# A change to a kernel

A Trainium2 kernel in Tile. Each change is traced through the code before it is run; then its result is given, and at the end why.

## The inputs

From the reference program:

~~~python
D_MODEL = 1024
BATCH = 1
SEQ = 512
DEPTH = 1
D_MIX = D_MODEL
SB_HEADS = 8
SB_HEAD_DIM = 64
SB_WIDTH = SB_HEADS * SB_HEAD_DIM
RW_HEADS = 8
RW_HEAD_DIM = 64
RW_WIDTH = RW_HEADS * RW_HEAD_DIM
LORA_W = 64
LORA_A = 64
LORA_G = 128
RW_IN = 3 * RW_WIDTH + LORA_W + LORA_A + LORA_G
SB_IN = 3 * SB_WIDTH
N_IN = SB_IN + RW_IN
Q_BLOCK = 128
N_GROUPS = 4
EXPERTS_PER_GROUP = 8
N_EXPERTS = N_GROUPS * EXPERTS_PER_GROUP
TOP_K_IN_GROUP = 2
D_EXPERT = 256
RMS_EPS = 1e-6
GN_EPS = 64e-5
HEAD_DIM = 64
A_Q_HEADS = 8
A_KV_HEADS = 2
A_WINDOW = 128
B_GROUPS = ((128, 1), (512, 4), (2048, 16))
B_HEADS_PER_GROUP = 8
A_WIDTH = A_Q_HEADS * HEAD_DIM
B_WIDTH = B_HEADS_PER_GROUP * HEAD_DIM
N_BRANCHES = 2
N_BUCKETS = 32
MAX_DISTANCE = 1024
REL_HEADS = A_Q_HEADS + len(B_GROUPS) * B_HEADS_PER_GROUP
IN_WIDTH = sum(PROJ_SIZES)
EPS = 1e-6
NEG_INF = -1e30
_drawn_inputs = setup_inputs
def setup_inputs(seed=0):
    out = dict(first_inputs(seed))
    for name, value in second_inputs(seed + 1).items():
        if name != "x":
            out[name + "_2"] = value
    return out
def setup_inputs(seed=0):
    import zlib
    import numpy as np
    out = dict(_drawn_inputs(seed))
    spreads = {}
    factors = {'sb_out_g': 3.172,
     'rw_w2': 4.104,
     'rw_a0': 3.041,
     'rw_k_k': 3.72,
     'rw_k_a': 4.116,
     'rw_ln_w': 3.579,
     'rw_ln_b': 4.055,
     'router_grp_b': 6.473,
     'router_exp_b': 5.078,
     'final_norm_g': 2.838,
     'norm_gain_2': 8.0,
     'q_norm_a_2': 8.0,
     'k_norm_a_2': 8.0,
     'q_norm_b_2': 8.0,
     'k_norm_b_2': 8.0,
     'sink_a_2': 8.0,
     'b_merge_2': 8.0}
    for name, (base, spread) in spreads.items():
        noise = np.random.default_rng([zlib.crc32(name.encode()), seed]).standard_normal(out[name].shape)
        drawn = base * np.exp(spread * noise) if base else spread * noise
        out[name] = jnp.asarray(drawn.astype(out[name].dtype))
    for name, factor in factors.items():
        out[name] = (out[name] * factor).astype(out[name].dtype)
    return out
~~~

## The kernel

This version passes the check below. Parts that the changes do not touch are left out, as marked.

~~~python
import math
from contextlib import ExitStack
import numpy as np
import concourse.bass as bass
import concourse.tile as tile
from concourse import mybir
from concourse.masks import make_identity
F = mybir.dt.float32
R = mybir.dt.float32r
BF = mybir.dt.bfloat16
I32 = mybir.dt.int32
AF = mybir.ActivationFunctionType
OP = mybir.AluOpType
# ... lines 14 to 16 left out
S, D = 512, 1024
NT = S // 128
KD = D // 128
# ... lines 20 to 32 left out
CST = {}
# ... lines 34 to 38 left out
BIAS = [(128, 128, 384, 1, 1, 0), (64, 64, 256, 1, 1, 512), (64, 0, 128, 4, 1, 896), (64, 0, 128, 4, 4, 1152)]
# ... lines 40 to 42 left out
    for hw, off, width, stride, dil, c0 in BIAS:
# ... lines 44 to 54 left out
ROWS = {}
# ... lines 56 to 62 left out
def make_consts():
    c = np.zeros((128, CST_W), np.float32)
    def put(n, a):
        c0, w = CST[n]
        c[:a.shape[0], c0:c0 + w] = a
# ... lines 68 to 89 left out
    tok = np.stack([np.broadcast_to(128 * np.arange(4)[None, :] - 512, (128, 4)), np.broadcast_to(q[:, None], (128, 4))], 2)
# ... lines 91 to 99 left out
    for n, (_, k) in ROWS.items():
# ... lines 101 to 149 left out
class K:
# ... lines 151 to 161 left out
    def split(self, src, hi, lo, scale=None):
        nc = self.nc
        if scale is None:
            i = nc.scalar.activation(hi, src, AF.Copy)
            j = nc.vector.tensor_tensor(lo, src, hi.bitcast(F), op=OP.subtract)
        else:
            i = nc.scalar.activation(hi, src, AF.Copy, scale=scale)
            j = nc.vector.scalar_tensor_tensor(lo, src, scale, hi.bitcast(F), op0=OP.mult, op1=OP.subtract)
        return i.ins, j.ins
    def mm3(self, out, lh, ll, rh, rl, first, last):
        mm = self.nc.tensor.matmul
        mm(out, lh, rh, start=first, stop=False)
        mm(out, lh, rl, start=False, stop=False)
        mm(out, ll, rh, start=False, stop=last)
# ... lines 176 to 186 left out
        self.DR = self.pool("dram", space=DRAM)
    def consts(self, pool, first, last):
        c0, c1 = CST[first][0], CST[last][0] + CST[last][1]
# ... lines 190 to 196 left out
    def pc(self, n, j):
        r0, k = ROWS[n]
        return self.par[:, r0 + j:r0 + j + 1]
    def pa(self, name="pa"):
        return self.PS.tile([128, 512], F, name=name, tag="pa", bufs=2)
    def pb(self, name="pb"):
        return self.PS.tile([128, 512], F, name=name, tag="pb", bufs=2)
    def p1(self, name, tag):
        return self.PS.tile([128, 512], F, name=name, tag=tag, bufs=1)
    def bias_vectors(self, el):
# ... lines 207 to 210 left out
        self.vec = self.DR.tile([32, NVEC], F, name="vec")
        for c0 in range(0, NVEC, 512):
            n = min(512, NVEC - c0)
            oh = el("oh")
            nc.gpsimd.dma_start(oh[0:33, 0:n], a["buckets"][:, c0:c0 + n])
# ... lines 216 to 218 left out
            nc.scalar.activation(nv[0:32, 0:n], ps[0:32, 0:n], AF.Copy, scale=-1.0)
            nc.gpsimd.dma_start(self.vec[:, c0:c0 + n], nv[0:32, 0:n])
    def rsqrt(self, out, ss, scale, eps):
        nc = self.nc
        nc.vector.tensor_scalar(out, ss, scale, eps, op0=OP.mult, op1=OP.add)
# ... lines 224 to 229 left out
    def phase1(self):
        nc, a = self.nc, self.a
        tt, ts, stt = nc.vector.tensor_tensor, nc.vector.tensor_scalar, nc.vector.scalar_tensor_tensor
# ... lines 233 to 235 left out
        one = lambda name, shape, dt=F, **kw: self.t(P1, name, shape, dt, **kw)
# ... lines 237 to 241 left out
        def wsplit(src, shape, w=None):
            if w is None:
                w = wload(src, shape)
            wh, wl = (one(n, list(shape), R, tag="wx", bufs=4) for n in ("wh", "wl"))
            self.split(w, wh, wl)
            return wh, wl
        def dense(jobs):
            nxt = jobs[0][0]()
            for j, (_, run) in enumerate(jobs):
                cur = nxt
                nxt = jobs[j + 1][0]() if j + 1 < len(jobs) else None
                yield from run(*cur)
        def fm(j, sink):
            def run(wh, wl):
                ps = self.p1("u", ("pw", "so")[j - 2]) if j in (2, 3) else self.pa("u")
                for k in range(KD):
                    self.mm3(ps, wh[:, k, :], wl[:, k, :], xh(k), xl(k), k == 0, k == KD - 1)
                    if k == 3:
                        yield 2.6
                sink(ps)
                yield 2.6
            return lambda: wsplit(a["wi"][j], (128, KD, 128)), run
        PA = self.PA = self.tc.alloc_tile_pool(name="p1a", bufs=1, side="right", reuse_waits="tile")
        a_ = lambda name, shape, dt=F, **kw: self.t(PA, name, shape, dt, **kw)
# ... lines 266 to 269 left out
        vs = self.t(self.RG, "vs", [128, NT, 512], tag="ew4")
        pcd = a_("pcd", [128, 4, NCH])
        nb = [a_("nb", [4, 512], bufs=2) for _ in range(2)]
        PB = self.tc.alloc_tile_pool(name="p1b", bufs=1, side="right", reuse_waits="tile")
        PE = self.tc.alloc_tile_pool(name="p1e", bufs=1, side="right", reuse_waits="tile")
        e_ = lambda name, shape, dt=F, **kw: self.t(PE, name, shape, dt, **kw)
        el = lambda name, shape=(128, 512), dt=F: e_(name, list(shape), dt, tag="el", bufs=EL)
# ... lines 277 to 282 left out
        w0 = wload(a["wi"][0], (128, KD, 128))
        for k in range(1, KD // 2):
            xload(k)
        ps = self.pb("prow")
        nc.tensor.transpose(ps[:, :NROWS], rows, eye[:NROWS, :NROWS])
        par = nc.vector.tensor_copy(self.par, ps[:, :NROWS])
        r0, n = ROWS["shift_mu"]
        ts(self.omu, self.par[:, r0:r0 + n], -1.0, 1.0, op0=OP.mult, op1=OP.add)
        r0, n = ROWS["rw_k_a"]
        omka = a_("omka", [128, n])
        ts(omka, self.par[:, r0:r0 + n], -1.0, 1.0, op0=OP.mult, op1=OP.add)
        ones = el("ones", [128, 128])
        nc.gpsimd.memset(ones, 1.0)
        sa = [el("sa") for _ in range(2)]
        with self.tc.issue_after(par.ins):
            first = wsplit(None, (128, KD, 128), w0)
            for k in range(KD):
                x = xT[k // 4][:, k % 4, :]
                self.tc.keep_in_program_order(nc.scalar.activation(xh(k), x, AF.Copy, scale=self.pc("norm_mix_g", k)))
                stt(xl(k), x, self.pc("norm_mix_g", k), xh(k).bitcast(F), op0=OP.mult, op1=OP.subtract)
# ... lines 303 to 312 left out
        def norm():
# ... lines 314 to 323 left out
            nc.scalar.activation(rsb, rsp, AF.Copy)
# ... lines 325 to 333 left out
        for p in range(4):
            ts(hrk[:, p, :], hind[:, p % 2, :], self.pc("rw_r_k", p), None, op0=OP.mult)
# ... lines 336 to 338 left out
        def lerp(ps, j, out, view=lambda z: z):
# ... lines 340 to 343 left out
            nc.scalar.activation(y, u[:, 1:513], AF.Copy, scale=self.omu[:, j:j + 1])
            stt(out, view(u[:, 0:512]), self.pc("shift_mu", j), view(y), op0=OP.mult, op1=OP.add)
        late_bonus = []
        def rw_dense(hf):
# ... lines 348 to 358 left out
            def key(j):
                def f(ps):
                    p = 2 * hf + j
                    lerp(ps, 4 + p, kt[j])
                    if j == 1:
                        for q in range(2):
                            sq[q] = el("sq")
                            nc.scalar.activation(sq[q], kt[q], AF.Square, scale=self.pc("rw_k_k", 2 * hf + q))
# ... lines 367 to 388 left out
            def elem(p, j):
# ... lines 390 to 395 left out
                nc.scalar.activation(sg, yw, AF.Sigmoid, bias=self.pc("rw_w0", p))
                al = el("al")
                nc.scalar.activation(al, ya, AF.Sigmoid, bias=self.pc("rw_a0", p))
# ... lines 399 to 403 left out
                def decay(sgn):
                    dd = el("dd", [128, NCH, 65])
                    nc.gpsimd.memset(dd[:, :, 0:1], 0.0)
                    nc.scalar.activation(dd[:, :, 1:65], ch(sg), AF.Exp, scale=sgn * CDEC)
# ... lines 408 to 414 left out
                stt(kk, k, self.pc("rw_k_k", p), rnb, op0=OP.mult, op1=OP.mult)
# ... lines 416 to 418 left out
                gt(kk, al, kk, op=OP.mult)
                tt(bk[p][:, :, 0:64], Pi[:, :, 1:65], ch(kk), op=OP.mult)
                nc.scalar.activation(al, al, AF.Identity, scale=self.pc("rw_k_a", p), bias=omka[:, p:p + 1])
                gt(al, al, k, op=OP.mult)
                gt(bk[p][:, :, 64:128], Pi[:, :, 1:65], ch(al), op=OP.mult)
                gt(k, r, al, op=OP.mult)
# ... lines 425 to 429 left out
            late_bonus.append(bonus)
# ... lines 431 to 436 left out
        def rwkv(hf, states=iter(()), gate=iter(())):
            rw_ = lambda name, shape, dt=F, **kw: self.t(PB, name, shape, dt, **kw)
# ... lines 439 to 441 left out
            tiles = {}
# ... lines 443 to 455 left out
            def inverse():
# ... lines 457 to 463 left out
                for b in range(2):
                    bs = slice(32 * b, 32 * b + 32)
# ... lines 466 to 470 left out
                nc.scalar.activation(X8[64:128, 0:1024], X8[0:64, 0:1024], AF.Copy)
# ... lines 472 to 480 left out
                nc.scalar.activation(fv[:, :, 0, :], TT[0:64], AF.Copy)
# ... lines 482 to 486 left out
                tiles["T"] = T2.rearrange("p (a c h) t -> p a c h t", a=2, h=2)
                yield CR[hf][1]
            def front_a(p):
                W = self.t(self.RG, "W", [128, NCH, 2, 128], tag=f"ew{1 + 2 * (p % 2)}")
                tiles[p] = [bk[p], W]
                for c4 in range(2):
# ... lines 493 to 495 left out
                    nc.scalar.activation(bk[p][:, c4 * 4:c4 * 4 + 4, :], ps.rearrange("p (c t) -> p c t", t=128), AF.Copy)
# ... lines 497 to 501 left out
                    nc.scalar.activation(W[0:64, c4 * 4:c4 * 4 + 4, :, 0:64], pqv[0:64], AF.Copy)
                    nc.scalar.activation(W[64:128, c4 * 4:c4 * 4 + 4, :, 64:128], pqv[64:128], AF.Copy)
# ... lines 504 to 509 left out
                for h in range(2):
                    nc.scalar.activation(W[0:64, :, h, 64:128], ps[64 * h:64 * h + 64, :].rearrange("p (c t) -> p c t", t=64), AF.Copy)
                    yield CR[hf][2]
            def front_b(p):
                pp = p % 2
                BK, W = tiles[p]
                T = tiles["T"][:, pp]
# ... lines 517 to 531 left out
                for c4 in range(2):
# ... lines 533 to 537 left out
                    for h in range(2):
# ... lines 539 to 542 left out
                        else:
                            nc.scalar.activation(wv, pv, AF.Copy, scale=-1.0)
# ... lines 545 to 547 left out
                for c in range(NCH):
                    for h in range(2):
                        hs = slice(64 * h, 64 * h + 64)
# ... lines 551 to 554 left out
                for c in range(NCH):
                    for h in range(2):
                        hs = slice(64 * h, 64 * h + 64)
# ... lines 558 to 564 left out
                tiles[p] += [Rt, Mt, bv]
                yield CR[hf][3]
                if p % 2:
                    self.half = hf + 1
            def chain(p):
                pp = p % 2
                BK, W, Rt, Mt, _ = tiles[p]
# ... lines 572 to 574 left out
                for c in range(NCH):
                    if c < NCH - 1:
                        for h in range(2):
                            hs = slice(64 * h, 64 * h + 64)
# ... lines 579 to 582 left out
                    for h in range(2):
                        hs = slice(64 * h, 64 * h + 64)
# ... lines 585 to 589 left out
            def rest(p, po):
                pp = p % 2
                O = dd_("O", [128, NCH, 64])
                nc.scalar.activation(O, po.rearrange("p (c t) -> p c t", t=64), AF.Copy)
# ... lines 594 to 604 left out
                bv = tiles[p][4]
# ... lines 606 to 608 left out
                for c in range(NCH):
                    for h in range(2):
                        hs = slice(64 * h, 64 * h + 64)
                        nc.tensor.matmul(ps[hs, c * 64:(c + 1) * 64], O[hs, c, :], eye[hs, hs], start=True, stop=True)
                y = rw_("zo", [128, 512], bufs=4)
                ts(y, ps, self.pc("rw_ln_w", p), self.pc("rw_ln_b", p), op0=OP.mult, op1=OP.add)
# ... lines 615 to 622 left out
            def whole(p):
                po = yield from chain(p)
                yield from rest(p, po)
            p0, p1 = pr2
            yield from blend((chunks(p0), 1), (states, SW[0]))
            if hf == 0:
                late_bonus.pop()()
            yield from blend((chunks(p1), 1), (gate, SW[1]))
            yield from blend((inverse(), SW[2]), (front_a(p0), SW[3]))
            yield from blend((front_b(p0), SW[4]), (front_a(p1), SW[3]))
            yield from blend((front_b(p1), SW[4]), (whole(p0), SW[5]))
            tails[hf] = p1, chain(p1), rest
        sb_ = lambda name, shape, dt=F, **kw: self.t(SB, name, shape, dt, **kw)
# ... lines 636 to 639 left out
        def vjob(c, kh, st):
            def run(wh, wl):
                if kh == 0:
                    st[c] = [self.pa("v") for _ in range(2)]
                for i in range(NT):
                    ps = st[c][i // 2][:, (i % 2) * 256:(i % 2) * 256 + 256]
                    for k in range(4):
                        t0 = slice(i * 128, (i + 1) * 128)
                        self.mm3(ps, xh(4 * kh + k)[:, t0], xl(4 * kh + k)[:, t0], wh[:, k, :], wl[:, k, :],
                                 kh == 0 and k == 0 and i % 2 == 0, kh == 1 and k == 3 and i % 2 == 1)
                    if i % 2:
                        for m in (i - 1, i) if kh else ():
                            nc.scalar.activation(vs[:, m, c * 256:(c + 1) * 256], st[c][i // 2][:, (m % 2) * 256:(m % 2) * 256 + 256],
                                                 AF.Copy, scale=rs[:, m:m + 1])
                        yield 2.6
            return lambda: wsplit(a["wv"][c, kh], (128, 4, 256)), run
        oT, turn = [None] * 4, []
        def sb(p):
# ... lines 658 to 660 left out
            def s0(i, h):
                N = 128 * (i + 1)
                hs = slice(64 * h, 64 * h + 64)
# ... lines 664 to 666 left out
                nc.scalar.activation(sm[:, 0:N], pz[:, 0:N], AF.Sigmoid, scale=-0.125)
                sp = s2_("sp")
                nc.scalar.activation(sp[:, 0:N], pz[:, 0:N], AF.Sigmoid, scale=0.125)
# ... lines 670 to 678 left out
            def s1(i, h):
# ... lines 680 to 685 left out
                nc.scalar.activation(wt[:, 0:N], pw[:, 0:N], AF.Copy)
                st[i, h] = wt
            def s2(i, h):
# ... lines 689 to 691 left out
                o = slice((2 * i + h) * 64, (2 * i + h) * 64 + 64)
                c0 = (2 * p + h) * 64
                for b in range(i + 1):
                    nc.tensor.matmul(po[:, o], wt[:, b * 128:(b + 1) * 128], vs[:, b, c0:c0 + 64], start=(b == 0), stop=(b == i))
            def fin0():
                on = s2_("on")
                nc.scalar.activation(on, st["o"], AF.Copy)
# ... lines 699 to 706 left out
            def fin1():
# ... lines 708 to 711 left out
                nc.scalar.activation(oT[p], ps, AF.Copy, scale=self.pc("sb_out_g", p))
                self.dump(f"osb{p}", oT[p])
            n = len(inst)
            for j in range(n + 2):
                if j == 2 and turn:
                    turn.pop()()
                if j < n:
                    s0(*inst[j])
                if 0 <= j - 1 < n:
                    s1(*inst[j - 1])
# ... lines 722 to 725 left out
            turn.append(fin1)
# ... lines 727 to 729 left out
        def parts(r):
            for k in range(K0[r], K0[r] + 2):
                self.split(zo[k - 4] if k > 3 else oT[k], oh(2 * r + k - K0[r]), ol(2 * r + k - K0[r]))
        def wo_first():
            nonlocal oh, ol, acc
            oh, ol = self.halves("oh", "ol")
            while self.half < 2:
# ... lines 737 to 742 left out
            yield from dense([wo_rows(r, c) for r in range(2) for c in range(2)])
        def wo_mm(i, r, w):
            ps = self.pa("wo")
            t0 = slice(i * 128, (i + 1) * 128)
            for k in range(2):
                self.mm3(ps, oh(2 * r + k)[:, t0], ol(2 * r + k)[:, t0], w[0][:, k, :], w[1][:, k, :], k == 0, k == 1)
# ... lines 749 to 751 left out
        def wo_rows(r, c):
            def run(*w):
                for i in range(NT):
                    o = acc[i // 2][:, i % 2, c * 512:(c + 1) * 512]
                    tt(o, o, wo_mm(i, r, w), op=OP.add)
                    yield 1.3
            return wo_load(r, c), run
        def wo_last():
            def run(*w0):
                w = [w0, wo_load(3, 1)()]
                late = []
                for i, c in ((0, 0), (1, 0), (0, 1), (1, 1), (2, 0), (2, 1), (3, 0), (3, 1)):
                    o = slice(c * 512, (c + 1) * 512)
                    tt(self.h[:, i, o], acc[i // 2][:, i % 2, o], wo_mm(i, 3, w[c]), op=OP.add)
                    for g in late:
                        next(g, None)
                    if c:
                        late.append(self.route(i, xn[i], one))
                        next(late[-1])
                    yield 1.3
                for g in late:
                    for _ in g:
                        pass
            return wo_load(3, 0), run
        def run(g):
            for _ in g:
                pass
        def mixing():
            yield from rwkv(0)
            po = []
            def states():
                po.append((yield from tails[0][1]))
            def gate():
                p, _, rest = tails[0]
                yield from rest(p, po[0])
            yield from rwkv(1, states(), gate())
            p, c, rest = tails[1]
            z = yield from c
            yield from rest(p, z)
        def filler():
            nonlocal SB, qk
            vst = {}
            yield from dense([vjob(c, kh, vst) for c in range(2) for kh in range(2)])
            yield from dense(rw_dense(1))
# ... lines 796 to 799 left out
            while self.half < 1:
                yield 0.0
            qk = self.t(self.LG, "qk", [128, 4, 512], tag="ew14"), one("qk", [128, 4, 512], tag="rb", bufs=2)
            for p in range(5):
                gens = []
                if p < 4:
                    gens.append((dense([fm(14 + 2 * p + j, sink_qk(2 * p + j)) for j in range(2)]), SW[6]))
                if p:
                    gens.append((sb(p - 1), SW[7]))
                if p == 4:
                    gens.append((wo_first(), SW[8]))
                yield from blend(*gens)
        SB = qk = None
        self.half = 0
        for n, _ in enumerate(dense(rw_dense(0))):
# ... lines 815 to 819 left out
        run(mix(mixing(), fill))
        run(fill)
        turn.pop()()
# ... lines 823 to 830 left out
        for n, _ in enumerate(dense([wo_rows(2, c) for c in range(2)] + [wo_last()])):
            if n == 4:
                self.router_weights()
            if n > 1 and self.nload < 14:
                self.load()
        self.dump("h1", self.h, lambda d: d.rearrange("(i p) f -> p i f", p=128))
        P1.release()
    def experts(self):
        nc, a = self.nc, self.a
        E = self.E = self.tc.alloc_tile_pool(name="p2a", bufs=1, side="right", reuse_waits="tile")
        e_ = lambda name, shape, dt=F: self.t(E, name, shape, dt)
# ... lines 842 to 846 left out
        self.xr = self.DR.tile([512, 1024], F, name="xr")
# ... lines 848 to 855 left out
        r0, _ = ROWS["norm_ffn_g"]
        self.router_weights = lambda: nc.vector.tensor_tensor(rw, rw, self.par[:, r0:r0 + 8, None].to_broadcast([128, 8, 36]), op=OP.mult)
    def ring(self):
        self.LG = self.tc.alloc_tile_pool(name="ringl", bufs=1, reuse_waits="tile")
        self.RG = self.tc.alloc_tile_pool(name="ringr", bufs=1, side="right", reuse_waits="tile")
# ... lines 861 to 873 left out
    def load(self, n=1):
        for _ in range(n):
            m = self.nload
            if m >= 96:
                return
            q, r = m // 6, m % 6
            nm, e = "gud"[r // 2], 2 * q + r % 2
            src, c = {"g": ("exp_w_gate", 8), "u": ("exp_w_up", 8), "d": ("exp_w_down", 2)}[nm]
            w = self.slot([128, c, 2048 // c], F, f"e{nm}{e}")
            self.nc.sync.dma_start(w, self.a[src][0][e].rearrange("(p c) f -> p c f", c=c))
            self.EW[nm, e] = w
# ... lines 885 to 903 left out
    def phase2(self):
# ... lines 905 to 907 left out
        t = lambda name, shape, dt=F, **kw: self.t(P, name, shape, dt, **kw)
        tt, ts, red = nc.vector.tensor_tensor, nc.vector.tensor_scalar, nc.vector.tensor_reduce
        stt = nc.vector.scalar_tensor_tensor
        self.load(16 - self.nload)
# ... lines 912 to 936 left out
        tt(eg, lg, b3(gm, 4), op=OP.subtract)
# ... lines 938 to 952 left out
        tt(e2, m2, m1, op=OP.subtract)
# ... lines 954 to 966 left out
        tok = self.c("tok").rearrange("p (i v) -> p i v", v=2)
        for j in range(2):
            for v in range(2):
                nc.gpsimd.tensor_tensor(meta[:, j, :, :, v, :], Mk[:, j], tok[:, :, v, None, None].to_broadcast([128, NT, 2, 16]), op=OP.mult)
# ... lines 971 to 1012 left out
        tt(ok, self.rest, w, op=OP.mult)
        tt(tmp, Mv, ok[:, :, :, None].to_broadcast([128, 2, NT, 32]), op=OP.mult)
        tt(cmb, tmp[:, 0], tmp[:, 1], op=OP.add)
        self.cmbd = self.DR.tile([32, 512], F, name="cmbd")
# ... lines 1017 to 1036 left out
        with self.tc.issue_after(self.cmb_out):
            self.load(ER - self.nload)
        P = self.tc.alloc_tile_pool(name="p2f", bufs=1, reuse_waits="tile")
        io = self.c("io512")
        def ffn_up(q):
# ... lines 1042 to 1051 left out
            for n, c0 in (("g", 0), ("u", 256)):
                for c in range(8):
                    for k in range(2):
                        es = slice(64 * k, 64 * k + 64)
                        nc.tensor.matmul(ph[es, c0:c0 + 256], xt[:, c, es], EW[n, 2 * q + k][:, c, :], start=(c == 0), stop=(c == 7))
            hm = t("hm", [128, 2, 128], bufs=HB)
            g, u = (ph[:, c0:c0 + 256].rearrange("p (q c) -> p c q", c=2) for c0 in (0, 256))
# ... lines 1059 to 1062 left out
        def ffn_down(q, hm):
# ... lines 1064 to 1067 left out
            nc.scalar.activation(hT, pT[:, 0:256].rearrange("p (c s) -> p c s", c=2), AF.Copy)
            yh = t("yh", [128, 1024], R, bufs=2)
            yl = t("yl", [128, 1024], R, bufs=2)
            for hf in range(2):
                pd = self.p1("pd", "po" if hf else "pst")
                for c in range(2):
                    for k in range(2):
                        es = slice(64 * k, 64 * k + 64)
                        nc.tensor.matmul(pd[es, :], hT[:, c, es], EW["d", 2 * q + k][:, c, hf * 512:(hf + 1) * 512],
                                         start=(c == 0), stop=(c == 1))
                o = slice(hf * 512, (hf + 1) * 512)
                self.split(pd, yh[:, o], yl[:, o], tb[:, q, 1:2])
# ... lines 1080 to 1082 left out
        def combine(ys, after=None):
# ... lines 1084 to 1096 left out
        def ahead():
            e_ = lambda name, dt=F: self.slot([128, 2, D], dt, name, True)
# ... lines 1099 to 1101 left out
            for kh in range(2):
                self.pin = self.split(w[:, 4 * kh:4 * kh + 4, :], hv[0][:, kh], hv[1][:, kh])
# ... lines 1104 to 1109 left out
            self.x2d = self.DR.tile([512, 1024], F, name="x2d")
            self.st3 = self.t(self.E, "st3", [128, 4, NT])
        def last(i):
            if i == 0:
                e_ = lambda name, dt=F: self.slot([128, 2, D], dt, name, True)
                self.junk = [e_("junk") for _ in range(2)]
# ... lines 1116 to 1118 left out
            s0, s1, r0, r = (self.st3[:, k, i:i + 1] for k in range(4))
            nc.scalar.activation(junk, h, AF.Square, accum_out=s0)
            if i == 0:
                nc.gpsimd.tensor_tensor(junk, h, self.fg, op=OP.mult)
                nc.scalar.activation(junk, junk, AF.Square, accum_out=s1)
            else:
                nc.vector.tensor_tensor_reduce(junk, junk, self.fg2, 1.0, 0.0, op0=OP.mult, op1=OP.add, accum_out=s1)
            ts(r, s0, 1e-6 / D, 1e-12, op0=OP.mult, op1=OP.add)
            stt(r, s1, 1.0 / D, r, op0=OP.mult, op1=OP.add)
# ... lines 1128 to 1130 left out
        for q in range(17):
# ... lines 1132 to 1137 left out
            if q:
                with ExitStack() as x:
# ... lines 1140 to 1142 left out
                    ys.append(ffn_down(q - 1, up))
                self.load(6)
# ... lines 1145 to 1150 left out
    def overflow(self):
        nc, a, tc = self.nc, self.a, self.tc
        tt = nc.vector.tensor_tensor
        n = nc.values_load(self.nrest[0:1, 0:1], min_val=0, max_val=1024)
        with tc.If(n > 0):
            P = tc.alloc_tile_pool(name="po", bufs=1, side="right")
            t = lambda name, shape, dt=F, **kw: self.t(P, name, shape, dt, **kw)
            gf = t("gfo", [128, 8])
            nc.sync.dma_start(gf, a["norm_ffn_g"][0].rearrange("(p c) -> p c", c=8))
            for i0 in (0, 2):
                xT = t("xTo", [128, 8, 256])
                for i in range(2):
                    xn = t("xno", [128, 8, 128], tag="W", bufs=2)
                    nc.sync.dma_start(xn.rearrange("p c q -> p (c q)"), self.xr[(i0 + i) * 128:(i0 + i + 1) * 128, :])
                    for c in range(8):
                        ps = self.pb("xTop")
                        nc.tensor.transpose(ps[:, 0:128], xn[:, c, :], self.ident)
                        nc.scalar.activation(xT[:, c, i * 128:(i + 1) * 128], ps[:, 0:128], AF.Copy, scale=gf[:, c:c + 1])
                with tc.For_i(0, 32, 1) as e:
# ... lines 1170 to 1177 left out
                    ph = [self.pa("guo") for _ in range(2)]
# ... lines 1179 to 1185 left out
                    for i in range(2):
                        hm = t("hmo", [128, 2, 128])
                        g, u = (ph[i][:, c0:c0 + 256].rearrange("p (q c) -> p c q", c=2) for c0 in (0, 256))
# ... lines 1189 to 1194 left out
                        nc.scalar.activation(hT[:, i], pT[:, 0:256].rearrange("p (c s) -> p c s", c=2), AF.Copy)
                    wd = [W("exp_w_down", 1, h) for h in range(2)]
                    for i in range(2):
                        for hf in range(2):
# ... lines 1199 to 1201 left out
                            hv = self.h[:, i0 + i, hf * 512:(hf + 1) * 512]
                            nc.vector.scalar_tensor_tensor(hv, pd, cc[:, i0 + i:i0 + i + 1], hv, op0=OP.mult, op1=OP.add)
            P.release()
    def phase3(self):
        nc, a = self.nc, self.a
        tt, ts, red = nc.vector.tensor_tensor, nc.vector.tensor_scalar, nc.vector.tensor_reduce
        P = self.tc.alloc_tile_pool(name="p3", bufs=1, reuse_waits="tile")
        t = lambda name, shape, dt=F, **kw: self.t(P, name, shape, dt, **kw)
        eye = self.ident
        gpar = t("gpar", [128, 2])
        for j, n in enumerate(("q_norm_a_2", "q_norm_b_2")):
            ts(gpar[:, j:j + 1], self.pc(n, 0), -0.125, None, op0=OP.mult)
# ... lines 1214 to 1219 left out
        def load(src, kd=KD):
            w = t("w3", [128, kd, 256], tag="wr", bufs=2)
            nc.sync.dma_start(w, src)
            return w
        ahead = load(a["w2"][1])
        gg = t("gg", [128, KD])
        r0, r1 = ROWS["final_norm_g"][0], ROWS["norm_gain_2"][0]
        tt(gg, self.par[:, r0:r0 + KD], self.par[:, r1:r1 + KD], op=OP.mult)
        ah = t("ah", [128, KD, S], R)
        al = t("al", [128, KD, S], R)
        def turn(k, i0, n):
            ps = self.pb("x3T")
            for j in range(n):
# ... lines 1233 to 1252 stand in the diff
                else:
                    wh, wl = wx("wh3", [128, 4, 256]), wx("wl3", [128, 4, 256])
                    self.split(w[:, 4 * kh:4 * kh + 4, :], wh, wl)
                if kh == 0:
                    ps = [self.pa("tm") for _ in range(2)]
                for i in range(NT):
# ... lines 1259 to 1274 stand in the diff
                self.split(w[:, :, j * 128:(j + 1) * 128], wh, wl)
                ps = self.pa("fm")
                for k in range(kd):
# ... lines 1278 to 1284 stand in the diff
                sq = t("qsq", [128, 256], bufs=2)
                nc.scalar.activation(sq, ps, AF.Square)
# ... lines 1287 to 1295 stand in the diff
                for j, (raw, ss, h) in enumerate(pair):
                    tt(sc[:, :, 64 * j:64 * j + 64], raw[:, :, 64 * h:64 * h + 64],
                       ss[:, :, h:h + 1].to_broadcast([128, NT, 64]), op=OP.mult)
# ... lines 1299 to 1305 stand in the diff
            pend = None
            for sec, post in steps:
                n, it = 0, iter(())
                g, r = sec, None
                while True:
                    try:
                        next(g)
                    except StopIteration as e:
                        r = e.value
                        break
                    yield
                    n += 1
                    if n == 2 and pend is not None:
                        yield from pend
                        pend = None
                if pend is not None:
                    yield from pend
                pend = post(r) if post else None
            if pend is not None:
                for _ in range(wait):
                    yield
                yield from pend
        def scores(qt, kt, segs, bias, Pt, nm, sm, init):
            pz = [self.pb("az") for _ in range(2)]
            off = 0
            loc = []
            for (i, k0, k1, n) in segs:
                for j in range(2):
                    rows = slice(64 * j, 64 * j + 64)
                    nc.tensor.matmul(pz[j][:, off:off + k1 - k0], qt[rows, i * 128:(i + 1) * 128], kt[rows, k0:k1], start=True, stop=True)
                loc.append((i, k0, k1, n, off))
# ... lines 1337 to 1342 left out
            for (i, k0, k1, n, o) in loc:
                N = k1 - k0
                for j in range(2):
                    nc.scalar.activation(Pt[:, n, j, 0:N], Pt[:, n, j, 0:N], AF.Exp, bias=nm[:, n, j:j + 1], scale=-1.0,
                                         accum_out=sm[:, n, j:j + 1])
        def bias_half(g, heads):
            hw, off, W, stride, dil, c0 = BIAS[g]
# ... lines 1350 to 1352 left out
            for h0, n in heads:
                nc.gpsimd.dma_start(b[:, at:at + n, :], bass.AP(tensor=v.tensor, offset=v.offset + h0 * NVEC + c0,
                                                                ap=[[1, 128], [NVEC, n], [1, W]]))
                at += n
            def f(h):
                def z(i, j, k0, k1):
                    return b[:, h(j), W - (k1 - i * 128 + off):W - (k0 - i * 128 + off)]
                return z
            return f
        qaT, kaT = [], []
        va = t("va", [128, NT, 128])
        raws = []
        def keep(x):
            raws.append(x)
            return None
# ... lines 1368 to 1378 stand in the diff
            for c in range(2):
                for i in range(NT):
                    for p in (2 * c, 2 * c + 1):
                        units.append((c, i, p))
            st = {}
            n = len(units)
            for j in range(n + 2):
                if j < n:
                    c, i, p = units[j]
                    if bt[c] is None:
                        bt[c] = bias_half(0, [(2 * c, 2), (2 * c + 4, 2)])
# ... lines 1390 to 1393 left out
                    scores(qaT[p], kaT[0], [(i, k0, k1, 0)], bt[c](lambda j, p=p: 2 * j + p % 2), Pt, nm, sm, lambda j: nsink[:, p + 4 * j:p + 4 * j + 1])
# ... lines 1395 to 1402 left out
                if 0 <= j - 1 < n:
                    Pt, k0, k1 = st[j - 1]
                    PT = []
                    for h in range(2):
# ... lines 1407 to 1411 left out
                        PT.append(z)
                    st[j - 1] = PT, k0, k1
                if 0 <= j - 2 < n:
# ... lines 1415 to 1419 left out
                    o = slice((p % 2) * 128, (p % 2) * 128 + 128)
                    for m, b in enumerate(range(k0, k1, 128)):
                        for h in range(2):
                            nc.tensor.matmul(po[64 * h:64 * h + 64, o], va[:, b // 128, 64 * h:64 * h + 64], PT[h][:, m * 128:(m + 1) * 128],
                                             start=(b == k0), stop=(b + 128 == k1))
                    if p % 2:
                        nc.vector.tensor_copy(yaT[:, 2 * c:2 * c + 2, i * 128:(i + 1) * 128], po[:, 0:256].rearrange("p (a b) -> p a b", a=2))
                yield
        def qk_b(half):
            qT, kT = [[] for _ in range(3)], [[] for _ in range(3)]
            steps = []
# ... lines 1431 to 1439 stand in the diff
            vs, v0 = q_("vbs", [128, NT, 256]), q_("vb0", [64, 256])
            raw = t("raw", [128, NT, 256], bufs=2)
            def put(dst):
                def f(i, ps):
# ... lines 1444 to 1457 stand in the diff
        W0 = [(0, 192), (64, 320), (192, 448), (320, 512)]
        def att_b(half, qT, kT, vs, v0, vv):
            segs = [[[(i, *W0[i], i) for i in (0, 1)], [(i, *W0[i], i) for i in (2, 3)]]]
            segs += [[[(i, i * 128, i * 128 + 128, i) for i in range(NT)]]] * 2
            bt = [bias_half(g + 1, [(8 * (g + 1) + 4 * half, 4)]) for g in range(3)]
            pairs = []
            for p in range(2):
                Pt = [q_(f"Pb{g}", [128, NT, 2, 128 if g else 256], bufs=2) for g in range(3)]
                nm, sm = q_("nmb", [128, 3, NT, 2], bufs=2), q_("smb", [128, 3, NT, 2], bufs=2)
                for g in range(3):
                    for sg in segs[g]:
# ... lines 1469 to 1474 left out
                sd = self.DR.tile([512, 8], F, name="sd", tag="sd", bufs=2)
# ... lines 1476 to 1492 left out
                fd = self.DR.tile([512, 4], F, name="fd", tag="fd", bufs=2)
# ... lines 1494 to 1498 left out
                pairs.append((Pt, f, fr))
                yield
            work = []
            for p in range(2):
                for g in range(3):
                    for sg in ([segs[g][0], segs[g][1]] if g == 0 else [segs[g][0]]):
                        work.append((p, g, sg))
            st = {}
            n = len(work)
            for u in range(n + 1):
                if u < n:
                    p, g, sg = work[u]
                    Pt, f, fr = pairs[p]
                    blocks = []
                    for (i, k0, k1, m) in sg:
# ... lines 1514 to 1518 left out
                        for c0, c1 in cuts:
                            for j in range(2):
                                blocks.append((i, j, c0, c1, c0 == k0, Pt[g][:, i, j, c0 - k0:c1 - k0]))
                    PT = []
                    for b in range(2):
                        ps = self.p1("pbT", ("pw", "so")[b])
                        z = q_("PT", [128, 512], bufs=4)
                        blk = blocks[4 * b:4 * b + 4]
                        for m, (i, j, c0, c1, _, src) in enumerate(blk):
                            nc.tensor.transpose(ps[0:c1 - c0, m * 128:(m + 1) * 128], src, eye)
                        if all(c1 - c0 == 128 for (_, _, c0, c1, _, _) in blk):
# ... lines 1530 to 1534 left out
                        PT += [(z[0:c1 - c0, m * 128:(m + 1) * 128], i, j, c0, c1, first) for m, (i, j, c0, c1, first, _) in enumerate(blk)]
                    st[u] = PT
                if u >= 1:
# ... lines 1538 to 1541 left out
                    for (z, i, j, c0, c1, first) in st.pop(u - 1):
                        h = slice((2 * p + j) * 64, (2 * p + j) * 64 + 64)
                        rows = slice(64 * j, 64 * j + 64)
                        if g == 0:
                            lhs = v0[0:64, h] if c0 == 0 else vs[0:c1 - c0, c0 // 128, h]
                            nc.tensor.matmul(po[rows, i * 128:(i + 1) * 128], lhs, z, start=(i == 0 and first), stop=False)
                        else:
                            nc.tensor.matmul(po[rows, :].rearrange("p (l r) -> p r l", r=4)[:, i, :], vv[g - 1][:, i, h], z,
                                             start=False, stop=(g == 2 and i == NT - 1))
                    if (u - 1) % 4 == 3:
                        nc.vector.tensor_copy(ybT[:, 2 * half + p, :], po)
                yield
# ... lines 1554 to 1563 stand in the diff
            self.tc.keep_in_program_order(nc.vector.scalar_tensor_tensor(
                self.h[:, i, :], self.h[:, i, :], self.st3[:, 2, i:i + 1], self.fg, op0=OP.mult, op1=OP.mult))
            nc.sync.dma_start(self.x2d[i * 128:(i + 1) * 128, :], self.h[:, i, :])
        self.E.release()
        self.RG.release()
        PQ = self.tc.alloc_tile_pool(name="p3q", bufs=1, reuse_waits="tile")
        Q = self.tc.alloc_tile_pool(name="p3a", bufs=1, reuse_waits="tile")
        run((proj, 1))
        yh, yl = [None] * 8, [None] * 8
        rows = lambda z: [z[:, k, :] for k in range(KD)]
        def gated(y, o, c, new):
            def f(j, ps):
# ... lines 1576 to 1582 stand in the diff
            return fm(load(a["w2"][21 + o // 2 + c]), rows(ah), rows(al), KD, f)
        def gates_a():
            for c in range(2):
                yield from gated(yaT, 0, c, slot)
        def take(g, n):
            for _ in range(n):
                yield next(g)
        qT, kT, proj = qk_b(0)
        run((proj, PW[0]), (att_a(), 1))
        for half in range(2):
            vs, v0, vv, proj = v_b(half)
            att = att_b(half, qT, kT, vs, v0, vv)
            run((proj, PW[1 + half]), (take(att, 10), 1))
            if half == 0:
                qT, kT, proj = qk_b(1)
                run((proj, PW[3]), (att, 1))
            else:
                run((gates_a(), PW[4]), (att, 1))
# ... lines 1601 to 1606 left out
        def mg_sink(c):
            def f(j, ps):
                nc.scalar.activation(mg[:, 2 * c + j, :], ps, AF.Sigmoid, bias=self.pc("b_merge_2", 2 * c + j))
            return f
        for c in range(2):
            run((gated(ybT, 4, c, lambda n, dt: self.t(Q, n, [128, 512], dt, bufs=2 if n == "sg" else 4)), 1))
        for c in range(8):
            run((fm(load(a["w2"][25 + c]), rows(ah), rows(al), KD, mg_sink(c)), 1))
        for o, nme in ((0, "wba"), (4, "wbb")):
            def br_sink(c):
                def f(j, ps):
                    z = mg[:, 2 * o + 2 * c + j, :]
                    tt(z, z, ps, op=OP.mult)
                    if o:
                        tt(mg[:, 2 * c + j, :], mg[:, 2 * c + j, :], z, op=OP.add)
                        self.split(mg[:, 2 * c + j, :], ah[:, 2 * c + j, :], al[:, 2 * c + j, :])
                return f
# ... lines 1624 to 1636 stand in the diff
    def all(self):
        self.setup()
        self.phase1()
        self.phase2()
        self.phase3()
_OUT = ((1, 512, 1024), "float32")
def kernel(**inputs):
    import concourse.bacc as bacc
    from concourse.bass_utils import run_bass_kernel_spmd
    nc = bacc.Bacc("TRN2", target_bir_lowering=False, num_devices=1)
    arrays, args = {}, {}
# ... lines 1648 to 1657 left out
~~~

## The check

Each version is built for the chip and then run in the instruction-level simulator with its race detector on. The run must end, and the outputs must be finite and agree with the reference within bounds. A version can fail by a data race, a semaphore race, a deadlock, NaN or inf, wrong values, a read of memory that it has not written, or a refusal by the build. The simulator fills memory that was never written with NaN and refuses most reads of bytes that still belong to an earlier tile. Tile gives a tile its slot at its first write; tiles of one tag take their slots in the order in which the code first writes them, while other ready work may be reordered; a deadlock over slots is found when the kernel is built.

## Change 1, to the kernel above

~~~diff
--- before.py
+++ after.py
@@ -1233,20 +1233,15 @@
                 i = i0 + j
                 nc.tensor.matmul(ps[:, j * 128:(j + 1) * 128], self.h[:, i, k * 128:(k + 1) * 128], self.dg3[:, i, :],
                                  start=True, stop=True)
-            o = slice(i0 * 128, (i0 + n) * 128)
-            self.split(ps[:, 0:n * 128], ah[:, k, o], al[:, k, o], gg[:, k:k + 1])
+            o = lambda z: z[:, k, :].rearrange("p (r l) -> p r l", r=4)[:, :, 32 * i0:32 * (i0 + n)]
+            self.split(ps[:, 0:n * 128].rearrange("p (l r) -> p r l", r=4), o(ah), o(al), gg[:, k:k + 1])
         for k in range(KD):
             turn(k, 0, 2)
-        turn_last = lambda: [turn(k, 2, 2) for k in range(KD)]
         yT = self.h.rearrange("p i f -> p (i f)").rearrange("p (a b s) -> p a b s", a=2, b=4)
         yaT, ybT = yT[:, 0], yT[:, 1]
         q_ = lambda name, shape, dt=F, **kw: self.t(Q, name, shape, dt, **kw)
         slot = lambda name, dt=F: self.t(PQ, name, [128, 512], dt, tag="qk", bufs=17)
-        tiles = {
-            1: lambda z, i: z[:, i * 128:(i + 1) * 128],
-            4: lambda z, i: z.rearrange("p (l r) -> p r l", r=4)[:, i, :],
-        }
-        def tok(w, dil, sink):
+        def tok(w, sink):
             for kh in range(2):
                 if w is None:
                     wh, wl = self.hv0[kh]
@@ -1259,16 +1254,16 @@
                     o = lambda i: ps[i // 2][:, (i % 2) * 256:(i % 2) * 256 + 256]
                     for k in range(4):
                         z = 4 * kh + k
-                        self.mm3(o(i), tiles[dil](ah[:, z, :], i), tiles[dil](al[:, z, :], i), wh[:, k, :], wl[:, k, :],
+                        self.mm3(o(i), ah[:, z, i * 128:(i + 1) * 128], al[:, z, i * 128:(i + 1) * 128], wh[:, k, :], wl[:, k, :],
                                  z == 0 and i % 2 == 0, z == KD - 1 and i % 2 == 1)
                     if i % 2:
                         if kh:
                             sink(i - 1, o(i - 1))
                             sink(i, o(i))
                         yield
-        def tm(c0, dil, sink):
+        def tm(c0, sink):
             w = None if c0 == 0 else ahead if c0 == 256 else load(a["w2"][c0 // 256])
-            yield from tok(w, dil, sink)
+            yield from tok(w, sink)
         def fm(w, xh, xl, kd, sink):
             for j in range(2):
                 wh, wl = wx("wh3", [128, kd, 128]), wx("wl3", [128, kd, 128])
@@ -1278,7 +1273,7 @@
                     self.mm3(ps, wh[:, k, :], wl[:, k, :], xh[k], xl[k], k == 0, k == kd - 1)
                 sink(j, ps)
                 yield
-        def normed(c0, dil):
+        def normed(c0):
             raw = t("raw", [128, NT, 256], bufs=2)
             ss = t("qss", [128, NT, 4], bufs=2)
             def sink(i, ps):
@@ -1287,9 +1282,9 @@
                 nc.scalar.activation(raw[:, i, :], ps, AF.Copy)
                 red(ss[:, i, :], sq.rearrange("p (h t) -> p h t", t=64), axis=AX.X, op=OP.add)
                 self.rsqrt(ss[:, i, :], ss[:, i, :], 1.0 / 64, 1e-6)
-            yield from tm(c0, dil, sink)
+            yield from tm(c0, sink)
             return raw, ss
-        def turned(blocks, gain, out):
+        def turned(blocks, gain, out, dil):
             for n, pair in enumerate(blocks):
                 z = slot("qkT")
                 sc = q_("qsc", [128, NT, 128], bufs=2)
@@ -1299,7 +1294,10 @@
                 ps = self.p1("qT", ("pw", "so")[n % 2])
                 for i in range(NT):
                     nc.tensor.transpose(ps[:, i * 128:(i + 1) * 128], sc[:, i, :], eye)
-                nc.scalar.activation(z, ps, AF.Copy, scale=gain)
+                if dil == 1:
+                    nc.scalar.activation(z.rearrange("p (l r) -> p r l", r=4), ps.rearrange("p (r l) -> p r l", r=4), AF.Copy, scale=gain)
+                else:
+                    nc.scalar.activation(z, ps, AF.Copy, scale=gain)
                 out.append(z)
                 yield
         def late(*steps, wait=0):
@@ -1368,11 +1366,13 @@
         def after_q(x):
             raws.append(x)
             (r0, s0), (r1, s1) = raws[0], raws[1]
-            return turned([((r0, s0, p), (r1, s1, p)) for p in range(4)], gpar[:, 0:1], qaT)
+            return turned([((r0, s0, p), (r1, s1, p)) for p in range(4)], gpar[:, 0:1], qaT, 1)
         def after_k(x):
             r, s = x
-            nc.scalar.activation(va, r[:, :, 128:256], AF.Copy)
-            return turned([((r, s, 0), (r, s, 1))], self.pc("k_norm_a_2", 0), kaT)
+            vd = self.DR.tile([512, 128], F, name="vad")
+            nc.gpsimd.dma_start(vd.rearrange("(p r) x -> p r x", r=4), r[:, :, 128:256])
+            nc.gpsimd.dma_start(va, vd.rearrange("(i p) x -> p i x", p=128))
+            return turned([((r, s, 0), (r, s, 1))], self.pc("k_norm_a_2", 0), kaT, 1)
         def att_a():
             units = []
             bt = [None] * 2
@@ -1431,9 +1431,9 @@
             for g in range(3):
                 dil = 4 if g else 1
                 for c0, gain, lst in ((768, gpar[:, 1:2], qT), (2304, self.pc("k_norm_b_2", 0), kT)):
-                    def post(x, gain=gain, out=lst[g]):
-                        return turned([((x[0], x[1], 2 * p), (x[0], x[1], 2 * p + 1)) for p in range(2)], gain, out)
-                    steps.append((normed(c0 + 512 * g + 256 * half, dil), post))
+                    def post(x, gain=gain, out=lst[g], dil=dil):
+                        return turned([((x[0], x[1], 2 * p), (x[0], x[1], 2 * p + 1)) for p in range(2)], gain, out, dil)
+                    steps.append((normed(c0 + 512 * g + 256 * half), post))
             return qT, kT, late(*steps, wait=QW[half])
         def v_b(half):
             vv = []
@@ -1444,14 +1444,16 @@
                     nc.scalar.activation(dst[:, i, :], ps, AF.Copy)
                 return f
             def gen():
-                yield from tm(3840 + 256 * half, 1, put(raw))
-                nc.gpsimd.dma_start(vs[0:64, :, :], raw[64:128, :, :])
-                nc.gpsimd.dma_start(vs[64:128, 0:3, :], raw[0:64, 1:4, :])
-                nc.gpsimd.dma_start(v0, raw[0:64, 0, :])
+                yield from tm(3840 + 256 * half, put(raw))
+                vd = self.DR.tile([512, 256], F, name="vbd", tag="vbd", bufs=2)
+                nc.gpsimd.dma_start(vd.rearrange("(p r) x -> p r x", r=4), raw)
+                nc.gpsimd.dma_start(vs[:, 0:3, :], vd[64:448].rearrange("(i p) x -> p i x", p=128))
+                nc.gpsimd.dma_start(vs[0:64, 3, :], vd[448:512])
+                nc.gpsimd.dma_start(v0, vd[0:64])
                 for g in (1, 2):
                     v = q_(f"vb{g}", [128, NT, 256])
                     vv.append(v)
-                    yield from tm(3840 + 512 * g + 256 * half, 4, put(v))
+                    yield from tm(3840 + 512 * g + 256 * half, put(v))
             return vs, v0, vv, gen()
         nat = lambda z: z.rearrange("(i p) x -> p i x", p=128)
         res = lambda z: z.rearrange("(p r) x -> p r x", r=4)
@@ -1554,10 +1556,10 @@
         def run(*gens):
             for _ in blend(*gens):
                 pass
-        proj = late((normed(0, 1), keep), (normed(256, 1), after_q), (normed(512, 1), after_k))
-        next(proj)
-        turn_last()
-        for _ in range(3):
+        proj = late((normed(0), keep), (normed(256), after_q), (normed(512), after_k))
+        for k in range(KD):
+            turn(k, 2, 2)
+        for _ in range(4):
             next(proj)
         self.rsqrt(self.st3[:, 2, :], self.st3[:, 0, :], 1.0 / D, 1e-6)
         for i in range(NT):
@@ -1576,7 +1578,8 @@
                 z = new("sg", F)
                 nc.scalar.activation(z, ps, AF.Sigmoid)
                 tt(z, z, ps, op=OP.mult)
-                tt(z, z, y[:, 2 * c + j, :], op=OP.mult)
+                tt(z.rearrange("p (r l) -> p r l", r=4), z.rearrange("p (r l) -> p r l", r=4),
+                   y[:, 2 * c + j, :].rearrange("p (l r) -> p r l", r=4), op=OP.mult)
                 k = o + 2 * c + j
                 yh[k], yl[k] = new("yh3", R), new("yl3", R)
                 self.split(z, yh[k], yl[k])
@@ -1624,13 +1627,14 @@
             for c in range(4):
                 run((fm(load(a[nme][c], 4), yh[o:o + 4], yl[o:o + 4], 4, br_sink(c)), 1))
         x2 = self.h
-        nc.sync.dma_start(x2, self.x2d.rearrange("(i p) f -> p i f", p=128))
+        nc.sync.dma_start(x2, self.x2d.rearrange("(p r) f -> p r f", r=4))
+        out = a["out"][0].rearrange("(p r) f -> p r f", r=4)
         for c in range(4):
             def out_sink(i, ps):
                 o = self.t(Q, "oo", [128, 256], bufs=3)
                 tt(o, ps, x2[:, i, c * 256:(c + 1) * 256], op=OP.add)
-                nc.sync.dma_start(a["out"][0, i * 128:(i + 1) * 128, c * 256:(c + 1) * 256], o)
-            run((tok(load(a["wo2"][c]), 1, out_sink), 1))
+                nc.sync.dma_start(out[:, i, c * 256:(c + 1) * 256], o)
+            run((tok(load(a["wo2"][c]), out_sink), 1))
         Q.release()
         PQ.release()
         P.release()
~~~

### Trace

1. Hunks in diff order.
 - `turn` writes `ah`/`al` through a `(r l)` view, and `turn_last` and `tiles` go.
 - `tok`, `tm` and `normed` lose `dil` and read contiguous 128-column slices.
 - `turned` gains `dil`, with a strided copy from PSUM tags `pw`/`so` into a `qk` slot when it is 1.
 - `after_k` routes `va` through a new DRAM tile `vad` [512,128].
 - `qk_b` passes `dil` to `turned`.
 - `v_b` fills `vs` and `v0` through DRAM tile `vbd` [512,256], bufs=2.
 - The start of `proj` is reordered around `turn(k, 2, 2)`.
 - `gated` multiplies through views.
 - The tail reloads `x2` and writes `out` with `(p r)` views.

2. `turn`. PSUM column c = 4l'+r holds token 128*i0 + c. The source view `"p (l r) -> p r l"` of 256 columns is [128, 4, 64]. The destination is `z[:, k, :].rearrange("p (r l) -> p r l", r=4)[:, :, 32 * i0:32 * (i0 + n)]`. With i0=0 that is l 0:64, and with i0=2 it is l 64:128, so the shapes are [128,4,64] on both sides. For i0=2, c=5: token 261 = 4*65+1, l'=1, r=1, destination l=65, column 193. So column 128r+l holds token 4l+r. The two calls per k cover 512 columns with no overlap and no gap. In `split`, ScalarE reads PSUM and writes SBUF, then VectorE reads one PSUM tensor, the `gg` scalar and `hi.bitcast(F)`. One PSUM tensor input is within the limit the Trainium skill's PSUM page states for VectorE. The view keeps three dims and a same-size bitcast.

3. Is `ah` read before the second half of the tokens is there? `tok` at i=0 now reads columns 0:128, which are tokens 0,4,...,508, so l 64:128 comes from i0=2. The new start runs `for k in range(KD): turn(k, 2, 2)` before any `next(proj)`. The generator body has not begun at the call `late(...)`, so every read follows both writes. The old order, with one `next` first, would have read unwritten columns. The move closes it.

4. Count of yields. Before: 1 + 3 nexts. Now: `for _ in range(4)`. `tok` yields at i=1 and i=3 for kh=0 and kh=1, four in all. So the first section's matmuls and sinks, including both reads of `self.hv0`, are emitted before `self.E.release()` as before. All `turn` reads of `self.h` also stand before the in-place scaling of `self.h`. `turn` takes `pb` banks and `tok` takes `pa` banks, so the new order creates no wait between their slots.

5. `normed`. Output row p of tile i is token 4p+i for every section. For the old dil=4 the stationary slice was `z.rearrange("p (l r) -> p r l", r=4)[:, i, :]` of natural columns, which is the same set in the same order. Groups 1 and 2 therefore see unchanged values. Squares and sums are per row, so order does not matter to them.

6. `turned`. `ps[:, i * 128 + p]` is token 4p+i. For dil 1: `z` viewed `(l r) -> p r l` takes `ps` viewed `(r l) -> p r l`, so z[4l+r] = ps[128r+l], which is token 4l+r. First: z[0]=ps[0]. Middle: z[257]=ps[192], token 257. Last: z[511]=ps[511]. All 512 columns are written. For dil 4 the plain copy keeps residue order. Is the right `dil` bound per group? `def post(x, gain=gain, out=lst[g], dil=dil)` binds at definition. `after_q` and `after_k` pass 1, matching `scores`, which slices natural keys. The copy is fp32 from PSUM to SBUF with stride 4, aligned to its element.

7. `va`. Source `r[:, :, 128:256]` is [128,4,128] with row (p,i) = token 4p+i. Destination `vd.rearrange("(p r) x -> p r x", r=4)` is row 4p+r. The read `"(i p) x -> p i x"` gives va[p,i] = token 128i+p. Both are fp32 on both sides, so no cast. The SBUF sides take partitions from dim 0 only. Does anything order the second DMA behind the first? The skill's DMA page says two DMAs on one queue are not ordered and a completion wait is needed. `vd` is a pool tile of `self.DR`, so the write and the read are tracked accesses of one tile and get the wait, and the same holds for `va` and its matmul readers.

8. Can `raw` be overwritten under the DMA? Tag `raw` has two slots, and the next tile of the tag waits for every accessor of the old one, the DMA included. In `late`, `pend` is emitted at n == 2, before the kh=1 sinks first write the third `raw`. The DMAs of `after_k` are emitted inside `post(r)`, before any further `raw`. No cycle over these slots.

9. `v_b`. Old: vs[p, i] is token 128i+64+p for both partition halves. New: `vd[64:448]` has 384 rows = 3*128, so vs[p,i] = token 64+128i+p for i 0..2. Then `vs[0:64, 3, :]` takes 448..511, and 64+384+p agrees. `v0` takes 0..63. vs[64:128, 3] is unwritten: who reads it? The window list W0 has last bounds (320, 512), and blocks on the 64-offset grid end with 448..512. `vs[0:c1 - c0, c0 // 128, h]` is then vs[0:64, 3], which is written. The lines forming `cuts` are left out, but the old code likewise left that region unwritten and the mapping is the same.
 The write covers all 512 rows of `vd`, so its reads meet written bytes only.

10. Slots in the second half. `vs`, `v0`, `vb1`, `vb2` are reused with `bufs` not given. `run((proj, PW[3]), (att, 1))` exhausts `att` of half 0 before `v_b(1)` starts, so all readers are already emitted. First-write order is still vs, v0, vb1, vb2. `vbd` has one tile per half in DRAM and cannot block. The SBUF footprint does not grow, since both new tiles are in DRAM.

11. Gates. `fm` streams `ah` whole, so `ps` has residue columns. `z` stays in residue order. `y[:, 2 * c + j, :]` is natural: `yaT` is stored at `i * 128:(i + 1) * 128` from natural queries, and `po` for `ybT` is natural for g=0 and goes through the `(l r)` view for g>0. The new operand `"p (l r) -> p r l"` picks y[4l+r] for z[128r+l], with matching shape [128,4,128]. Both SBUF inputs start at partition 0, so the different-quadrant hazard in the skill's VectorE page does not arise. In-place `z` has identical input and output patterns.

12. Is every later consumer in one order? `yh`/`yl` are residue, `mg` comes from `fm` on `ah` and is residue, and `tt(z, z, ps)` and the sum meet like with like. `split` then puts residue columns back in `ah`/`al`. `tok` gives row p of tile i = token 4p+i. `x2` loaded as `"(p r) f -> p r f"` holds x2[p,i] = token 4p+i from a naturally stored `x2d`. `out[:, i, c * 256:(c + 1) * 256]` writes row 4p+i. With i=0..3 and c=0..3 each output element is written once. The reload into `self.h` overwrites `yaT`/`ybT`, whose readers in `gated` come earlier and are tracked.

13. Name check. `out` in `phase3` is shadowed only by parameters in `turned` and `post`. No printed call still passes `dil` to `tok`, `tm` or `normed`: `out_sink`, `put(raw)`, `put(v)` and the `proj` line are all converted. `tiles` in phase3 has no printed use left.

14. Weighing. The permutation is consistent through all readers of `ah`, the shapes agree and the orders come from tracked tiles. The riskiest new access is the DRAM round trip for `vs`, closed by `vd` being a pool tile and by the 64:448 / 448:512 / 0:64 ranges. Next is the early read of `ah`, closed by the moved `turn(k, 2, 2)` loop. No fault was found, and the forecast is a pass.

Verdict before the run: it passes the check (chance of passing: 90 in 100).

### Result

The version passed the check. It also gave the right result on a Trainium2 chip.

## Why change 1 passed

A near version read memory that it had not written, or went out of bounds:

~~~text
RuntimeError: Attempt to read data for sbuf tensor ah_6273 (id: 723) accessed memory that's potentially conflicting with
  - eu28_5794 (line 873, 
~~~

From that version to this one:

~~~diff
--- before.py
+++ after.py
@@ -1238,5 +1238,4 @@
         for k in range(KD):
             turn(k, 0, 2)
-        turn_last = lambda: [turn(k, 2, 2) for k in range(KD)]
         yT = self.h.rearrange("p i f -> p (i f)").rearrange("p (a b s) -> p a b s", a=2, b=4)
         yaT, ybT = yT[:, 0], yT[:, 1]
@@ -1559,7 +1558,7 @@
                 pass
         proj = late((normed(0), keep), (normed(256), after_q), (normed(512), after_k))
-        next(proj)
-        turn_last()
-        for _ in range(3):
+        for k in range(KD):
+            turn(k, 2, 2)
+        for _ in range(4):
             next(proj)
         self.rsqrt(self.st3[:, 2, :], self.st3[:, 0, :], 1.0 / D, 1e-6)
~~~

The riskiest point is when the second half of `ah`/`al` is written. `turn` now stores token 4l+r in column 128r+l. `turn(k, 0, 2)` therefore fills only l 0:64 of each residue block, and `turn(k, 2, 2)` fills l 64:128. The first read in `tok`, `ah[:, z, i * 128:(i + 1) * 128]` at i=0, spans l 0:128 and needs both calls.

In the natural layout of the kernel before the change, the first `next(proj)` read columns 0:256, exactly what `turn(k, 0, 2)` had written, so `turn_last()` could follow it.

The near version kept that order with the new layout. Its first `next(proj)` emitted matmuls over columns 0:256, of which 64:128 and 192:256 had no write yet. The message says that a read of `ah_6273` conflicts with `eu28_5794`, an earlier tile's bytes.

The only functional difference is that `turn(k, 2, 2)` for all k now comes before the first `next(proj)`, with four `next` calls after it instead of one and three. The deciding rule comes from the check as stated and from the message: most reads of bytes that still belong to an earlier tile are refused, this one of `ah` among them.

The other accesses stay consistent: `turned`, `gated`, `x2` and `out` each apply the matching view, and `vad`/`vbd` are tracked pool tiles.

The trace in hindsight. The forecast was right. Step 3 decided it. It found that i=0 needs l 64:128 from i0=2, and that the old order "would have read unwritten columns", which is what the near version's run shows.

The recounts hold: token 261 goes to column 193, z[257] takes ps[192], four yields match four `next` calls, and 384 = 3*128 rows go to `vs[:, 0:3, :]`.

The pass settles the doubts about `vs[64:128, 3]`, which rested on the omitted `cuts` lines, and about the tracked DRAM round trips. The separate chip run gave the right result.

To carry over. When a change permutes the columns of a buffer that is filled in parts, recompute which parts the first reader needs, and check that all of those writes are emitted before it.
